# A change to a kernel

A Trainium2 kernel in Tile for eight cores. Each change is traced through the code before it is run; then its result is given, and at the end why.

## The inputs

From the reference program:

~~~python
D_MODEL = 1024
BATCH = 1
SEQ = 512
DEPTH = 2
GROUP_WIDTH = D_MODEL // 4
N_GROUP_HEADS = 4
HEAD_DIM = GROUP_WIDTH // N_GROUP_HEADS
SC_KERNEL = 3
CF_KERNEL = 31
FFN_KERNEL = 3
MOBA_BLOCK = 256
MOBA_TOPK = 3
QUERY_BLOCK = 128
ROPE_THETA = 500000.0
ROPE_DIM = HEAD_DIM // 4
MLA_Q_RANK = 3 * GROUP_WIDTH // 2
MLA_KV_RANK = GROUP_WIDTH // 2
MLA_NOPE_DIM = HEAD_DIM
MLA_ROPE_DIM = HEAD_DIM // 2
MLA_V_DIM = HEAD_DIM
D_FF = ((8 * D_MODEL // 3 + 127) // 128) * 128
EPS = 1e-6
NEG = -1e30
SC_COLS = 3 * GROUP_WIDTH
CF_COLS = 2 * GROUP_WIDTH
MOBA_COLS = 3 * GROUP_WIDTH
MLA_COLS = MLA_Q_RANK + MLA_KV_RANK + MLA_ROPE_DIM
IN_COLS = SC_COLS + CF_COLS + MOBA_COLS + MLA_COLS
SPLITS = (SC_COLS, SC_COLS + CF_COLS, SC_COLS + CF_COLS + MOBA_COLS)
MIX_WIDTH = 4 * GROUP_WIDTH
kernel_name = "hybrid_parallel_conv_moba_mla_block"
_drawn_inputs = setup_float32
def setup_float32(seed: int = 0) -> dict:
    key = jax.random.key(0)
    ks = jax.random.split(key, 20)
    f32 = jnp.float32
    def nrm(k, shape, scale):
        return jax.random.normal(k, shape, f32) * scale
    def gain(k, shape):
        return 1.0 + 0.02 * jax.random.normal(k, shape, f32)
    L = DEPTH
    return {
        "x": jax.random.normal(ks[0], (BATCH, SEQ, D_MODEL), f32),
        "norm_mix_pre": gain(ks[1], (L, D_MODEL)),
        "norm_mix_post": gain(ks[2], (L, D_MODEL)),
        "norm_ffn_pre": gain(ks[3], (L, D_MODEL)),
        "norm_ffn_post": gain(ks[4], (L, D_MODEL)),
        "w_in": nrm(ks[5], (L, D_MODEL, IN_COLS), D_MODEL ** -0.5),
        "conv_a": nrm(ks[6], (L, SC_KERNEL, GROUP_WIDTH), SC_KERNEL ** -0.5),
        "conv_b": nrm(ks[7], (L, CF_KERNEL, GROUP_WIDTH), CF_KERNEL ** -0.5),
        "conv_b_bias": nrm(ks[8], (L, GROUP_WIDTH), 0.01),
        "ln_b_gain": gain(ks[9], (L, GROUP_WIDTH)),
        "ln_b_bias": nrm(ks[10], (L, GROUP_WIDTH), 0.01),
        "mla_q_norm": gain(ks[11], (L, MLA_Q_RANK)),
        "mla_kv_norm": gain(ks[12], (L, MLA_KV_RANK)),
        "w_uq": nrm(ks[13], (L, MLA_Q_RANK, N_GROUP_HEADS * (MLA_NOPE_DIM + MLA_ROPE_DIM)), MLA_Q_RANK ** -0.5),
        "w_ukv": nrm(ks[14], (L, MLA_KV_RANK, N_GROUP_HEADS * (MLA_NOPE_DIM + MLA_V_DIM)), MLA_KV_RANK ** -0.5),
        "w_out": nrm(ks[15], (L, MIX_WIDTH, D_MODEL), MIX_WIDTH ** -0.5),
        "w_ffn_up": nrm(ks[16], (L, D_MODEL, 2 * D_FF), D_MODEL ** -0.5),
        "conv_ffn": nrm(ks[17], (L, FFN_KERNEL, 2 * D_FF), FFN_KERNEL ** -0.5),
        "w_ffn_down": nrm(ks[18], (L, D_FF, D_MODEL), D_FF ** -0.5),
    }
def setup_float32(seed=0):
    import zlib
    import numpy as np
    out = dict(_drawn_inputs(seed))
    spreads = {}
    factors = {'norm_ffn_post': 3.274,
     'conv_b_bias': 4.33,
     'ln_b_gain': 10.462,
     'ln_b_bias': 35.045,
     'mla_q_norm': 8.0,
     'mla_kv_norm': 8.0}
    for name, (base, spread) in spreads.items():
        noise = np.random.default_rng([zlib.crc32(name.encode()), seed]).standard_normal(out[name].shape)
        drawn = base * np.exp(spread * noise) if base else spread * noise
        out[name] = __import__('jax').numpy.asarray(drawn.astype(out[name].dtype))
    for name, factor in factors.items():
        out[name] = (out[name] * factor).astype(out[name].dtype)
    return out
def setup_inputs():
    return {k: jnp.asarray(v).astype(jnp.bfloat16) for k, v in setup_float32(0).items()}
~~~

## The kernel

This version passes the check below. Parts that the changes do not touch are left out, as marked.

~~~python
import numpy as np
import ml_dtypes
from concourse import bass, mybir
BF = mybir.dt.bfloat16
F32 = mybir.dt.float32
F16 = mybir.dt.float16
ALU = mybir.AluOpType
ACT = mybir.ActivationFunctionType
AX = mybir.AxisListType
G8 = [list(range(8))]
ALLX = ("core_a", "core_b", "hbm")
HEADX = ("core_a", "core_b")
D = 1024
S = 512
# ... lines 15 to 28 left out
def _tables():
# ... lines 30 to 45 left out
    own = [rows[:, s, :].reshape(-1) for s in range(2)]
# ... lines 47 to 60 left out
    tm = np.concatenate([np.stack(mt), np.stack(mq2)], axis=2)
    return dict(
        tf=np.ascontiguousarray(tf).astype(np.float16),
        tm=np.ascontiguousarray(tm).astype(ml_dtypes.bfloat16),
    )
def kernel(tc, ins, outs):
    nc = tc.nc
    V, A, P, T = nc.vector, nc.scalar, nc.gpsimd, nc.tensor
    out = outs[0]
    import contextlib
    es = contextlib.ExitStack()
    with es:
        es.enter_context(tc.manual_schedule())
        cst = es.enter_context(tc.sbuf_pool(name="cst", bufs=1))
        wk = es.enter_context(tc.sbuf_pool(name="wk", bufs=1))
        rot2 = es.enter_context(tc.sbuf_pool(name="rot2", bufs=2))
        pmm = es.enter_context(tc.psum_pool(name="pmm", bufs=4))
        psm = es.enter_context(tc.psum_pool(name="psm", bufs=1))
        pac = es.enter_context(tc.psum_pool(name="pac", bufs=1))
        pwm = es.enter_context(tc.psum_pool(name="pwm", bufs=1))
        def mmt(shape=(128, 512), dt=F32, name="mm"):
            return pmm.tile(list(shape), dt, name=name, tag="mm")
# ... lines 83 to 85 left out
                for h in range(2)
            ]
        def smt(shape, dt=F32, name="sm"):
            return psm.tile(list(shape), dt, name=name, tag="sm")
        pidS = nc.sync.partition_id()
# ... lines 91 to 96 stand in the diff
        nc.sync.dma_start(out=xin[:], in_=ins["x"][0, :, :])
        stN = cst.tile([16, 128], BF, name="stN")
        nc.scalar.dma_start(out=stN[:], in_=ins["norm_mix_pre"][:, :].rearrange("l (k p) -> (l k) p", p=128))
        stQ = cst.tile([8, 128], BF, name="stQ")
        nc.scalar.dma_start(out=stQ[0:6, :], in_=ins["mla_q_norm"][:, :].rearrange("l (k p) -> (l k) p", p=128))
        nc.scalar.dma_start(out=stQ[6:8, :], in_=ins["mla_kv_norm"][:, :])
        A.preload_act_table_set("natural_log_exp_and_others")
        ident = cst.tile([128, 128], BF, name="ident")
# ... lines 105 to 110 stand in the diff
        stL = cst.tile([4, 256], BF, name="stL")
        stF = cst.tile([12, 352], BF, name="stF")
        ones = cst.tile([128, 128], BF, name="ones")
        V.memset(ones[:], 1.0)
        nJ = cst.tile([128, 128], BF, name="nJ")
        V.memset(nJ[:], -1.0 / 256)
        cen = cst.tile([128, 128], BF, name="cen")
        V.tensor_tensor(out=cen[:], in0=ident[:], in1=nJ[:], op=ALU.add)
        nid = cst.tile([128, 128], BF, name="nid")
        V.tensor_scalar(nid[:], ident[:], -1.0, None, ALU.mult)
# ... lines 121 to 124 left out
        W = []
        for l in range(L):
            w = {}
            w["T"] = cst.tile([128, 8, 3, 128], BF, name=f"wT{l}")
# ... lines 129 to 134 left out
            W.append(w)
        hS = pidS // 2
        def gate(dst, src):
            P.tensor_copy(dst, src)
        def load_m(l):
# ... lines 140 to 162 stand in the diff
            w = W[l]
            V.tensor_copy(w["M"][:, :, 544:560], w["M"][:, :, 528:544])
            V.tensor_copy(w["M"][:, :, 560:576], w["M"][:, :, 512:528])
        def rot_uq(l):
            w = W[l]
            V.tensor_copy(w["UQ"][:, :, 96:112], w["UQ"][:, :, 80:96])
            V.tensor_copy(w["UQ"][:, :, 112:128], w["UQ"][:, :, 64:80])
        def load_out(l):
            w = W[l]
            wo = ins["w_out"][l, :, :]
# ... lines 173 to 177 left out
        def load_up(l):
            w = W[l]
            wu = ins["w_ffn_up"][l, :, :].rearrange("(k p) n -> p k n", p=128)
            nc.sync.dma_start(out=w["U"][:, :, 0:352], in_=wu[:, :, bass.ds(pidS * 352, 352)])
            nc.sync.dma_start(out=w["U"][:, :, 352:704], in_=wu[:, :, bass.ds(pidS * 352 + 2816, 352)])
        def load_down(l):
            w = W[l]
            wd = ins["w_ffn_down"][l, :, :]
            nc.sync.dma_start(out=w["D"][:, 0:2, :], in_=wd[0:256, :].rearrange("(t p) n -> p t n", p=128))
            nc.sync.dma_start(out=w["D"][0:96, 2, :], in_=wd[256:352, :])
        tabf = cst.tile([128, 1920], F16, name="tabf")
        tabm = cst.tile([128, 320], BF, name="tabm")
        def load_tabf():
            nc.sync.dma_start(out=tabf[64:128, :], in_=dr["tf"][bass.ds(pidS, 1), :, :].rearrange("a p f -> (a p) f"))
        kt = tabf[:, 0:1088]
        cq = tabf[:, 1088:1600]
        mq = tabf[:, 1600:1856]
        mr = tabf[:, 1856:1920]
# ... lines 196 to 208 stand in the diff
            T.transpose(out=xtp[:, k, :], in_=xin[:, 128 * k : 128 * k + 128], identity=ident[0:64, 0:64])
        colsN = cst.tile([128, 16], F32, name="colsN")
        tp = smt([128, 16], BF, name="tpn")
        T.transpose(out=tp[:], in_=stN[:], identity=ident[0:16, 0:16])
        V.tensor_copy(colsN[:], tp[:])
        colsQ = cst.tile([128, 8], F32, name="colsQ")
        identh = cst.tile([128, 128], F16, name="identh")
        colsB = cst.tile([128, 48], F32, name="colsB")
        def gcol(n, l):
            t, o = (colsN, 8 * l) if n == 0 else (colsB, 16 * (n - 1) + 8 * l)
            return t[:, o : o + 8].unsqueeze(2).to_broadcast([128, 8, 64])
        xs = rot2.tile([128, 8, 64], BF, name="xs", tag="xs")
# ... lines 221 to 234 stand in the diff
        colsL = cst.tile([128, 2, 4], F32, name="colsL")
        def prep_colsA():
            tp = smt([128, 8], BF, name="tpq")
            T.transpose(out=tp[:], in_=stQ[:], identity=ident[0:8, 0:8])
            V.tensor_copy(colsQ[:], tp[:])
            tp = smt([64, 70], BF, name="tpa")
            T.transpose(out=tp[:], in_=stA[:], identity=ident[0:70, 0:70])
# ... lines 242 to 247 left out
            V.tensor_copy(identh[:], ident[:])
        def prep_late():
            stL2 = cst.tile([4, 2, 128], BF, name="stL2")
            V.tensor_copy(stL2[:].rearrange("q b (r p) -> q b r p", r=8), stL[:].rearrange("q (r b p) -> q b r p", r=8, b=2))
            tp = smt([128, 2, 4], BF, name="tpl")
            for b in range(2):
                T.transpose(out=tp[:, b, :], in_=stL2[:, b, :], identity=ident[0:4, 0:4])
            V.tensor_copy(colsL[:], tp[:])
            tf = smt([128, 3, 12], BF, name="tpf")
            for t in range(3):
                kt_ = 128 if t < 2 else 96
                T.transpose(out=tf[0:kt_, t, :], in_=stF[:, 128 * t : 128 * t + kt_], identity=ident[0:12, 0:12])
            V.tensor_copy(colsF[:, 0:2, :], tf[:, 0:2, :])
            V.tensor_copy(colsF[0:96, 2, :], tf[0:96, 2, :])
            tp = smt([128, 48], BF, name="tpb")
            T.transpose(out=tp[:], in_=stB[:], identity=ident[0:48, 0:48])
            V.tensor_copy(colsB[:], tp[:])
        Dg = []
        for l in range(L):
            Dg.append(dict(
                ff=cst.tile([128, 9, 128], BF, name=f"dff{l}"),
                ca=cst.tile([32, 3, 32], BF, name=f"dca{l}"),
# ... lines 270 to 274 left out
                E.tensor_scalar(Dg[l]["ca"][:, tap, :], ident[0:32, 0:32], colsA[0:32, 3 * l + tap : 1 + 3 * l + tap], None, ALU.mult)
            for m in range(8):
                E.tensor_scalar(Dg[l]["cb"][:, m, :], id4[:], colsC[:, l, m : m + 1], None, ALU.mult)
        def prep_ff(l, lo, hi, E):
            for i in range(lo, hi):
                half, t = divmod(i, 3)
# ... lines 281 to 288 left out
        vpad = cst.tile([32, 514], F16, name="vpad")
# ... lines 290 to 294 left out
        Vm = cst.tile([128, 4, 128], BF, name="Vm")
        VM = cst.tile([128, 4, 128], BF, name="VM")
# ... lines 297 to 306 left out
        def warm(n, cols=128):
            for _ in range(n):
                T.matmul(out=wsc[:, 0:cols], lhsT=ident[:], rhs=ones[:, 0:cols], start=True, stop=True)
# ... lines 310 to 318 left out
        class RstdX:
            def __init__(s, x):
                s.x = x
                s.sq = rot2.tile([128, 8, 64], BF, name="sq", tag="sq")
            def square(s, h):
                hs = slice(4 * h, 4 * h + 4)
                A.activation(out=s.sq[:, hs, :], in_=s.x[:, hs, :], func=ACT.Square)
            def sum(s):
                s.ps = smt([128, 64])
                colsum(s.sq, range(8), s.ps[:], 8)
            def keep(s):
                s.v = wk.tile([128, 64], F32, name="ssq")
                V.tensor_copy(s.v[:], s.ps[:])
            def rstd(s):
                r = rot2.tile([128, 64], F32, name="r", tag="r")
                rstd_of(r[:], s.ps[:], 1024)
                return r
        def post(x, yps, n, l, nxt):
# ... lines 337 to 341 left out
            if nxt is not None:
                xa = wk.tile([128, 8, 64], F32, name="xa", tag="xgm0" if nxt[0] else "xgf0")
                V.tensor_tensor(out=xa[:], in0=x[:], in1=gcol(*nxt), op=ALU.mult)
            for h in range(2):
                A.activation(out=sq[:, H[h], :], in_=yps[h], func=ACT.Square)
                V.tensor_tensor(out=yg[:, H[h], :], in0=yps[h], in1=gcol(n, l)[:, H[h], :], op=ALU.mult)
            warm(5)
            colsum(sq, range(0, 4), ps[:], 8)
            warm(3)
# ... lines 351 to 354 left out
            xs = rot2.tile([128, 8, 64], F16 if nxt == (0, 1) else BF, name="xs", tag="xs")
# ... lines 356 to 358 left out
            for h in range(2):
                if nxt is not None:
                    V.tensor_tensor(out=yn[:, H[h], :], in0=yg[:, H[h], :], in1=gcol(*nxt)[:, H[h], :], op=ALU.mult)
            for h in range(2):
                V.tensor_tensor(out=yn[:, H[h], :], in0=yn[:, H[h], :], in1=bc(r[:])[:, H[h], :], op=ALU.mult)
                V.tensor_tensor(out=xs[:, H[h], :], in0=xa[:, H[h], :], in1=yn[:, H[h], :], op=ALU.add)
            if nxt is not None:
                for h in range(2):
# ... lines 367 to 384 stand in the diff
            return xg[k // 4][:, :, 64 * (k % 4) : 64 * (k % 4) + 64]
        offs = [0, 256, 448, 576]
        class Attn:
            def __init__(s, qT, kT, Vt, scale, Y2, ob, rc):
                s.qT, s.kT, s.Vt, s.scale, s.Y2, s.ob = qT, kT, Vt, scale, Y2, ob
                s.diag = wk.tile([128, 2, 128], BF, name=f"diag{ob}")
                s.pT = wk.tile([128, 640], BF, name=f"pT{ob}")
                s.rc = rc
            def smax(s, t):
                N = 256 * (t + 1)
                sp = mmt(name="sp")
                T.matmul(out=sp[:, 0:N], lhsT=s.qT[:, 128 * t : 128 * t + 128], rhs=s.kT[:, 0:N], start=True, stop=False)
                T.matmul(out=sp[:, N - 256 : N], lhsT=ident[:], rhs=mskS, start=False, stop=True)
                m = rot2.tile([128, 1], F32, name="mx", tag="mx")
                V.reduce_max(out=m[:], in_=sp[:, 0:N], axis=AX.X)
                A.activation(out=s.diag[:, t, :], in_=nid[:], func=ACT.Copy, scale=m[:])
            def probs(s, gi):
                g = ((0, 1), (2, 3))[gi]
                st = mmt(name="st")
                g0 = offs[g[0]]
                for kb in g:
# ... lines 406 to 415 stand in the diff
                s.ov = mmt((128, 256), name="ov")
                for kb in range(4):
                    q0 = 64 * kb
                    T.matmul(out=s.ov[:, q0:256], lhsT=s.Vt[:, kb, :], rhs=s.pT[:, offs[kb] : offs[kb] + 256 - q0],
                             start=(kb == 0), stop=(kb == 3))
            def norm(s):
                ob, db = s.ob, 64 - s.ob
                rc = s.rc[ob : ob + 64, :]
                A.activation(out=rc, in_=s.ov[db : db + 64, :], func=ACT.Ln)
                A.activation(out=rc, in_=rc, func=ACT.Exp, scale=-1.0)
# ... lines 426 to 436 stand in the diff
            Ep = {}
            def proj(t, ks):
                if t not in Ep:
                    Ep[t] = mmt()
                for k in ks:
                    T.matmul(out=Ep[t][:].rearrange("p (r m) -> p r m", r=8), lhsT=w["T"][:, k, t, :], rhs=xk(xg, k), start=(k == 0), stop=(k == 7))
            def evict(t):
                e = wk.tile([128, 512], F16, name=f"E{t}")
                V.tensor_tensor(out=e[:], in0=Ep[t][:], in1=rgf, op=ALU.mult)
# ... lines 446 to 453 left out
            def zsum():
                for k in range(3):
                    T.matmul(out=zps[:, 0, :], lhsT=ones[:], rhs=csq[:, k, :], start=(k == 0), stop=(k == 2))
                T.matmul(out=zps[:, 1, :], lhsT=ones[:], rhs=csq[:, 3, :], start=True, stop=True)
# ... lines 458 to 460 left out
            kr = wk.tile([128, 64], F16, name="kr")
            def zgain():
                V.tensor_tensor(out=k1[64:96, :], in0=zm[64:96, 4, :], in1=mr[64:96, :], op=ALU.mult)
                V.tensor_tensor(out=k2[64:96, :], in0=zm[96:128, 4, :], in1=mr[96:128, :], op=ALU.mult)
                V.tensor_tensor(out=zg[:, 0:3, :], in0=zm[:, 0:3, :], in1=colsQ[:, 3 * l : 3 * l + 3].unsqueeze(2).to_broadcast([128, 3, 64]), op=ALU.mult)
                V.tensor_scalar(zg[:, 3, :], zm[:, 3, :], colsQ[:, 6 + l : 7 + l], None, ALU.mult)
            lnq = wk.tile([128, 2, 64], F32, name="lnq")
            rq = wk.tile([128, 2, 64], F32, name="rq")
# ... lines 469 to 479 stand in the diff
                    hs = slice(4 * h, 4 * h + 4)
                    V.tensor_tensor(out=h16[:, hs, :], in0=xgf[:, hs, :], in1=bc(r[:])[:, hs, :], op=ALU.mult)
                rot_in(0)
                prep_colsA()
                prep_conv(0, V)
                warm(10)
                own_down(h16)
                A.activation(out=csq[:], in_=zm[:, 0:4, :], func=ACT.Square)
                warm(6)
# ... lines 489 to 491 left out
                A.activation(out=lnq[:, 0, :], in_=zps[:, 0, :], func=ACT.Ln, scale=1.0 / 384, bias=epsc[:])
                A.activation(out=lnq[:, 1, :], in_=zps[:, 1, :], func=ACT.Ln, scale=1.0 / 128, bias=epsc[:])
            else:
                def rfn():
                    rs.square(0)
                    own_down(xs)
                    A.activation(out=csq[:], in_=zm[:, 0:4, :], func=ACT.Square)
                    rs.square(1)
                    warm(6)
                    zsum()
                    warm(2)
                    rs.sum()
                    zgain()
                    rs.keep()
                    return rs.rstd()
                xg, rg, r = gather_x(xs, rfn, "m", F16)
                rgf = rg[:].rearrange("p r m -> p (r m)")
                proj(1, range(8))
                ms = wk.tile([128, 2, 64], F32, name="ms")
                for i, n in enumerate((384, 128)):
                    V.scalar_tensor_tensor(out=ms[:, i, :], in0=rs.v[:], scalar=n * EPS / 1024, in1=zps[:, i, :], op0=ALU.mult, op1=ALU.add)
# ... lines 513 to 524 left out
            kg = wk.tile([128, 512], F16, name="kg")
            with tc.collective(replica_groups=G8, shared_outs=[mg[:], mkv[:], kg[64:96, :]], sems=1) as cc:
                i1 = cc.remote_dma_broadcast_einops(kg[64:96, :], kr[64:96, :], remote_sem=cc.sems[0], repeat="R p m -> S p (R m)")
                i1 += cc.remote_dma_broadcast_einops(mkv[:], m1[:, 3, :], remote_sem=cc.sems[0], repeat="R p m -> S p (R m)")
                i1 += cc.remote_dma_broadcast_einops(mg[:], m1[:, 0:3, :].rearrange("p k m -> p (k m)"), remote_sem=cc.sems[0], repeat="R p f -> S p R f")
                cc.wait_inc(cc.sems[0], i1, acquire=[mg[:], mkv[:], kg[64:96, :]])
# ... lines 531 to 535 left out
            E2 = evict(1)
# ... lines 537 to 539 left out
            A.activation(out=th[32:64, :], in_=gl[32:64, :], func=ACT.Exp, scale=-1.0)
            A.activation(out=th[32:64, :], in_=th[32:64, :], func=ACT.Ln, bias=1.0)
            A.activation(out=th[32:64, :], in_=th[32:64, :], func=ACT.Exp, scale=-1.0)
            E1 = evict(0)
            rk = mmt(name="rk")
            T.matmul(out=rk[64:128, :], lhsT=kt[64:128, 1024:1088], rhs=E2[64:128, :], start=True, stop=True)
            proj(2, range(8))
            rq_ = mmt(name="rqp")
            T.matmul(out=rq_[64:128, :], lhsT=kt[64:128, 1024:1088], rhs=E1[64:128, :], start=True, stop=True)
            t2 = wk.tile([128, 512], BF, name="t2", tag="t2")
            kT = wk.tile([128, 512], F16, name="kT", tag="kT")
            V.tensor_tensor(out=kT[64:128, :], in0=E2[64:128, :], in1=kt[64:128, 0:512], op=ALU.mult)
            V.tensor_tensor(out=t2[64:128, :], in0=rk[64:128, :], in1=kt[64:128, 512:1024], op=ALU.mult)
            V.tensor_tensor(out=kT[64:128, :], in0=kT[64:128, :], in1=t2[64:128, :], op=ALU.add)
            V.tensor_tensor(out=ush[0:32, 30:542], in0=E1[32:64, :], in1=th[32:64, :], op=ALU.mult)
            for j in range(1, 4):
                if j == 3:
                    V.tensor_copy(ush[32 * j : 32 * j + 32, 30 - j : 542 - j], ush[0:32, 30:542])
                else:
                    A.copy(out=ush[32 * j : 32 * j + 32, 30 - j : 542 - j], in_=ush[0:32, 30:542])
            q2 = wk.tile([128, 256], BF, name="q2")
            qT = wk.tile([128, 256], F16, name="qT")
            V.tensor_tensor(out=own256(qT[64:128, :]), in0=own(E1[64:128, :]), in1=own256(cq[64:128, 0:256]), op=ALU.mult)
            V.tensor_tensor(out=own256(q2[64:128, :]), in0=own(rq_[64:128, :]), in1=own256(cq[64:128, 256:512]), op=ALU.mult)
            V.tensor_tensor(out=qT[64:128, :], in0=qT[64:128, :], in1=q2[64:128, :], op=ALU.add)
            E3 = evict(2)
            qp = mmt(name="qp")
            for j in range(3):
                T.matmul(out=qp[:].rearrange("p (r m) -> p r m", r=8), lhsT=w["UQ"][:, j, :], rhs=mg[:, :, 64 * j : 64 * j + 64], start=(j == 0), stop=(j == 2))
            kp = mmt(name="kp")
            T.matmul(out=kp[0:64, :], lhsT=w["UKV"][:, 0:64], rhs=mkv[:], start=True, stop=True)
            A.copy(out=kg[0:64, :], in_=kp[0:64, :])
# ... lines 572 to 584 stand in the diff
            Y1b = wk.tile([64, 512], F16, name="Y1b")
            A.activation(out=Y1b[32:64, :], in_=cp2[32:64, :], func=ACT.Identity, bias=colsA[32:64, 68 + l : 69 + l])
            y1b = wk.tile([128, 2, 64], F16, name="y1b")
            with tc.collective(replica_groups=G8, shared_outs=[y1b[:]], sems=1) as cc:
                i1 = cc.remote_dma_broadcast_einops(y1b[:], Y1b[32:64, :], remote_sem=cc.sems[0], rearrange="R (a p) (S m) -> S (R p) a m", sizes=dict(a=2))
# ... lines 590 to 634 stand in the diff
            rstd_of(rl[:], lps, 256)
            xz = wk.tile([128, 2, 64], F32, name="xz")
            tl = wk.tile([128, 2, 64], F32, name="tl")
            for a in range(2):
                V.scalar_tensor_tensor(out=xz[:, a, :], in0=xc[:, a, :], scalar=colsL[:, a, l : l + 1], in1=rl[:], op0=ALU.mult, op1=ALU.mult)
# ... lines 640 to 642 left out
            ma.norm()
            A.activation(out=tl[:], in_=tl[:], func=ACT.Exp, scale=-1.0)
            ml.norm()
            y2g = wk.tile([128, 8, 32], F16, name="y2g")
            with tc.collective(replica_groups=G8, shared_outs=[y2g[:]], sems=1) as cc:
                i1 = cc.remote_dma_broadcast_einops(y2g[:], Y2[:], remote_sem=cc.sems[0], rearrange="R p (S i) -> S p R i")
                cc.wait_inc(cc.sems[0], i1, acquire=[y2g[:]])
            A.activation(out=tl[:], in_=tl[:], func=ACT.Ln, bias=1.0)
            A.activation(out=tl[:], in_=tl[:], func=ACT.Exp, scale=-1.0)
            yb = wk.tile([128, 2, 64], F16, name="yb")
            V.tensor_tensor(out=yb[:], in0=xz[:], in1=tl[:], op=ALU.mult)
            yps = acc2("yps")
            def wo(kk, j, rhs):
                T.matmul(out=yps[j // 4][:, j % 4, :], lhsT=w["O"][:, kk, 128 * j : 128 * j + 128], rhs=rhs,
                         start=(kk == 0 and j % 4 == 0), stop=(kk == 7), skip_group_check=True)
            for kk in range(2):
                for j in range(8):
                    wo(kk, j, y1g[:, kk, :])
            warm(16)
# ... lines 662 to 668 left out
        def ffn(x, xs, l):
            w = W[l]
            rs = RstdX(x)
            order = [3, 0, 4, 1, 5, 2]
            ups = {}
            def up_mm(i, ks):
                half, t = divmod(i, 3)
                kt_ = 128 if t < 2 else 96
                if i not in ups:
                    ups[i] = mmt()
                c0 = 352 * half + 128 * t
                for k in ks:
# ... lines 681 to 698 stand in the diff
            act = wk.tile([128, 3, 512], BF, name="act")
            tgs = {}
# ... lines 701 to 707 stand in the diff
                kt_ = 128 if t < 2 else 96
                if half == 0:
                    cp = mmt(name="cps")
                    for tap in range(3):
                        T.matmul(out=cp[0:kt_, :], lhsT=Dg[l]["ff"][0:kt_, 3 * i + tap, 0:kt_], rhs=U[i][0:kt_, tap : tap + 512], start=(tap == 0), stop=(tap == 2))
                    tgs[t] = rot2.tile([128, 512], F16, name="tg", tag="tg")
                    A.activation(out=tgs[t][0:kt_, :], in_=cp[0:kt_, :], func=ACT.Silu)
                    V.tensor_tensor(out=act[0:kt_, t, :], in0=tgs[t][0:kt_, :], in1=cvs[t][0:kt_, :], op=ALU.mult)
                else:
                    cv = rot2.tile([128, 512], F16, name="cv", tag="cv")
                    col = lambda tap: colsF[0:kt_, t, 6 + 3 * l + tap : 7 + 3 * l + tap]
                    V.tensor_scalar(cv[0:kt_, :], U[i][0:kt_, 0:512], col(0), None, ALU.mult)
                    for tap in (1, 2):
                        V.scalar_tensor_tensor(out=cv[0:kt_, :], in0=U[i][0:kt_, tap : tap + 512], scalar=col(tap), in1=cv[0:kt_, :], op0=ALU.mult, op1=ALU.add)
                    cvs[t] = cv
            up(order[0])
            for n in range(1, 6):
                up(order[n])
                conv(order[n - 1])
                if l == 0 and n < 4:
                    prep_ff(1, n - 1, n, A)
            PJ = [[0, 1], [2, 3], [4, 5], [6], [7]]
            pg = [wk.tile([128, 8, len(p), 64], BF, name=f"pg{i}") for i, p in enumerate(PJ)]
            PT = [wk.tile([128, len(p), 512], BF, name=f"PT{i}", tag=f"PT{i % 2}" if i < 3 else ("kT" if i == 3 else "t2")) for i, p in enumerate(PJ)]
            fps = acc2("fps")
            dps = {}
            def down(j, ts):
                if j not in dps:
                    dps[j] = mmt(name="dp")
                for t in ts:
                    kt_ = 128 if t < 2 else 96
                    T.matmul(out=dps[j][:], lhsT=w["D"][0:kt_, t, 128 * j : 128 * j + 128], rhs=act[0:kt_, t, :], start=(t == 0), stop=(t == 2))
            down(0, (0, 1))
            conv(order[5])
# ... lines 742 to 747 stand in the diff
            incs = []
# ... lines 749 to 755 stand in the diff
                            A.copy(out=PT[i][:, jj, :], in_=dps[j][:])
                    incs.append(cc.remote_dma_broadcast_einops(pg[i][:], PT[i][:], remote_sem=cc.sems[i], rearrange="R p j (S m) -> S p R j m"))
                for i in range(len(PJ)):
# ... lines 759 to 770 stand in the diff
        ops = [pac.tile([64, 512], BF, name=f"op{h}", tag=f"ac{h}") for h in range(2)]
        orow = wk.tile([64, 1024], BF, name="orow", tag="xrow")
        for k in range(8):
            T.transpose(out=ops[k // 4][:, 128 * (k % 4) : 128 * (k % 4) + 128], in_=xs[:, k, :], identity=ident[:])
        V.tensor_copy(orow[:, 0:512], ops[0][:])
        A.copy(out=orow[:, 512:1024], in_=ops[1][:])
        ogs = [wk.tile([64, 8, 256], BF, name=f"og{i}", tag=f"xg{'mf'[i // 2]}{i % 2}") for i in range(4)]
        with tc.collective(replica_groups=G8, shared_outs=[o[:] for o in ogs], sems=4) as cc:
            for i in range(4):
                i1 = cc.remote_dma_broadcast_einops(ogs[i][:], orow[:, 256 * i : 256 * i + 256], remote_sem=cc.sems[i], repeat="R p f -> S p R f")
            for i in range(4):
                cc.wait_inc(cc.sems[i], i1, acquire=[ogs[i][:]])
        for i in range(4):
            nc.sync.dma_start(out=out[0, :, 256 * i : 256 * i + 256].rearrange("(r p) c -> p r c", p=64), in_=ogs[i][:])
~~~

## The check

Each version is built for the chip and then run in the instruction-level simulator with its race detector on. The run must end, and the outputs must be finite and agree with the reference within bounds. A version can fail by a data race, a semaphore race, a deadlock, NaN or inf, wrong values, a read of memory that it has not written, or a refusal by the build. The simulator fills memory that was never written with NaN and refuses most reads of bytes that still belong to an earlier tile. Tile gives a tile its slot at its first write; tiles of one tag take their slots in the order in which the code first writes them, while other ready work may be reordered; a deadlock over slots is found when the kernel is built.

## Change 1, to the kernel above

~~~diff
--- before.py
+++ after.py
@@ -91,6 +91,7 @@
         pidG = nc.gpsimd.partition_id()
         pidV = nc.vector.partition_id()
         parV = pidV % 2
+        parA = nc.scalar.partition_id() % 2
         tb = _tables()
         dr = {k: nc.inline_tensor(v, name="tab_" + k) for k, v in tb.items()}
         xin = wk.tile([64, 1024], BF, name="xin", tag="xrow")
@@ -105,6 +106,10 @@
         P.memset(ident[:], 0.0)
         P.affine_select(out=ident[:], in_=ident[:], compare_op=ALU.not_equal, fill=1.0, base=0,
                         pattern=[[-1, 128]], channel_multiplier=1)
+        xg0 = [wk.tile([128, 8, 256], BF, name=f"xgm{h}", tag=f"xgm{h}") for h in range(2)]
+        rg0 = wk.tile([128, 8, 64], F32, name="rgm", tag="rgm")
+        es0 = contextlib.ExitStack()
+        cc0 = es0.enter_context(tc.collective(replica_groups=G8, shared_outs=[xg0[0][:], xg0[1][:], rg0[:]], sems=3))
         stA = cst.tile([70, 64], BF, name="stA")
         V.memset(stA[:], 0.0)
         stB = cst.tile([48, 128], BF, name="stB")
@@ -140,23 +145,20 @@
             w = W[l]
             wi = ins["w_in"][l, :, :].rearrange("(k p) n -> p k n", p=128)
             nc.sync.dma_start(out=w["M"][:, :, 0:544], in_=wi[:, :, 2048:2592])
-        def load_in(l):
-            w = W[l]
+        def load_t(l, t):
             wi = ins["w_in"][l, :, :].rearrange("(k p) n -> p k n", p=128)
-            if l:
-                load_m(l)
-            else:
-                gate(w["T"][0:1, 0, 1, 0:1], xs[0:1, 0, 0:1])
             sp = [
-                (1, 0, 32, 512, 32), (1, 32, 32, 1024, 32), (1, 64, 64, 1536, 64),
-                (0, 0, 32, 0, 32), (0, 32, 32, 768, 32), (0, 64, 64, 1280, 64),
-                (2, 0, 64, 1792, 64), (2, 64, 32, 256, 32),
+                [(0, 32, 0, 32), (32, 32, 768, 32), (64, 64, 1280, 64)],
+                [(0, 32, 512, 32), (32, 32, 1024, 32), (64, 64, 1536, 64)],
+                [(0, 64, 1792, 64), (64, 32, 256, 32)],
             ]
-            for t, c0, n, off, st in sp:
+            for c0, n, off, st in sp[t]:
                 nc.sync.dma_start(
-                    out=w["T"][:, :, t, c0 : c0 + n],
+                    out=W[l]["T"][:, :, t, c0 : c0 + n],
                     in_=wi[:, :, bass.ds((pidS if st == 32 else hS) * st + off, n)],
                 )
+        def load_u(l):
+            w = W[l]
             nc.sync.dma_start(out=w["UQ"][:, :, 0:96], in_=ins["w_uq"][l, :, :].rearrange("(k p) n -> p k n", p=128))
             nc.sync.dma_start(out=w["UKV"][:], in_=ins["w_ukv"][l, :, :])
         def rot_in(l):
@@ -196,13 +198,6 @@
         mskT = tabm[:, 0:64]
         mskS = tabm[:, 64:320]
         load_m(0)
-        load_tabf()
-        nc.gpsimd.dma_start(out=stA[6:68, 0:32], in_=ins["conv_b"][:, :, :].rearrange("l t c -> (l t) c"))
-        nc.gpsimd.dma_start(out=stA[0:6, 0:32], in_=ins["conv_a"][:, :, :].rearrange("l t c -> (l t) c"))
-        nc.gpsimd.dma_start(out=stA[68:70, 32:64], in_=ins["conv_b_bias"][:, :])
-        for n, nm in enumerate(["norm_mix_post", "norm_ffn_pre", "norm_ffn_post"]):
-            nc.gpsimd.dma_start(out=stB[16 * n : 16 * n + 16, :],
-                                in_=ins[nm][:, :].rearrange("l (k p) -> (l k) p", p=128))
         x = rot2.tile([128, 8, 64], F32, name="x", tag="x")
         xtp = pac.tile([128, 8, 64], BF, name="xtp", tag="ac0")
         for k in range(8):
@@ -221,14 +216,19 @@
         for h in range(2):
             hs = slice(4 * h, 4 * h + 4)
             V.tensor_tensor(out=xs[:, hs, :], in0=xtp[:, hs, :], in1=gcol(0, 0)[:, hs, :], op=ALU.mult)
+            inc0 = cc0.remote_dma_broadcast_einops(
+                xg0[h][:], xs[:, hs, :].rearrange("p k m -> p (k m)"), remote_sem=cc0.sems[h], repeat="R p f -> S p R f")
+        gate(W[0]["T"][0:1, 0, 1, 0:1], xs[0:1, 0, 0:1])
+        load_t(0, 1)
+        load_t(0, 0)
+        load_tabf()
+        nc.gpsimd.dma_start(out=stA[6:68, 0:32], in_=ins["conv_b"][:, :, :].rearrange("l t c -> (l t) c"))
+        nc.gpsimd.dma_start(out=stA[0:6, 0:32], in_=ins["conv_a"][:, :, :].rearrange("l t c -> (l t) c"))
+        nc.gpsimd.dma_start(out=stA[68:70, 32:64], in_=ins["conv_b_bias"][:, :])
+        for n, nm in enumerate(["norm_mix_post", "norm_ffn_pre", "norm_ffn_post"]):
+            nc.gpsimd.dma_start(out=stB[16 * n : 16 * n + 16, :],
+                                in_=ins[nm][:, :].rearrange("l (k p) -> (l k) p", p=128))
         V.tensor_copy(x[:], xtp[:])
-        load_in(0)
-        nc.sync.dma_start(out=tabm[:], in_=dr["tm"][bass.ds(pidS, 1), :, :].rearrange("a p f -> (a p) f"))
-        cf = ins["conv_ffn"][:, :, :].rearrange("l t n -> (l t) n")
-        for half in range(2):
-            nc.sync.dma_start(out=stF[6 * half : 6 * half + 6, :], in_=cf[:, bass.ds(pidS * 352 + 2816 * half, 352)])
-        nc.sync.dma_start(out=stL[0:2, :], in_=ins["ln_b_gain"][:, :])
-        nc.sync.dma_start(out=stL[2:4, :], in_=ins["ln_b_bias"][:, :])
         colsA = cst.tile([64, 70], F32, name="colsA")
         colsC = cst.tile([128, 2, 8], F32, name="colsC")
         colsF = cst.tile([128, 3, 12], F32, name="colsF")
@@ -367,18 +367,18 @@
                     V.tensor_tensor(out=yg[:, H[h], :], in0=yg[:, H[h], :], in1=bc(r[:])[:, H[h], :], op=ALU.mult)
                     V.tensor_tensor(out=xn[:, H[h], :], in0=x[:, H[h], :], in1=yg[:, H[h], :], op=ALU.add)
             return xn, xs
-        def gather_x(xs, rfn, nm, dt=BF):
-            xg = [wk.tile([128, 8, 256], dt, name=f"xg{nm}{h}", tag=f"xg{nm}{h}") for h in range(2)]
-            rg = wk.tile([128, 8, 64], F32, name=f"rg{nm}")
+        def gather_x(xs, rfn, nm, dt=BF, xg=None):
+            xg = xg or [wk.tile([128, 8, 256], dt, name=f"xg{nm}{h}", tag=f"xg{nm}{h}") for h in range(2)]
+            rg = wk.tile([128, 8, 64], F32, name=f"rg{nm}", tag=f"rg{nm}")
             with tc.collective(replica_groups=G8, shared_outs=[xg[0][:], xg[1][:], rg[:]], sems=3) as cc:
                 for h in range(2):
                     inc = cc.remote_dma_broadcast_einops(
                         xg[h][:], xs[:, 4 * h : 4 * h + 4, :].rearrange("p k m -> p (k m)"),
                         remote_sem=cc.sems[h], repeat="R p f -> S p R f")
+                for h in range(2):
+                    cc.wait_inc(cc.sems[h], inc, acquire=[xg[h][:]])
                 r = rfn()
                 inc2 = cc.remote_dma_broadcast_einops(rg[:], r[:], remote_sem=cc.sems[2], repeat="R p f -> S p R f")
-                for h in range(2):
-                    cc.wait_inc(cc.sems[h], inc, acquire=[xg[h][:]])
                 cc.wait_inc(cc.sems[2], inc2, acquire=[rg[:]])
             return xg, rg, r
         def xk(xg, k):
@@ -406,10 +406,14 @@
                     q0 = 64 * kb
                     o0 = offs[kb] - g0
                     n = 256 - q0
-                    T.matmul(out=st[:, o0 : o0 + n], lhsT=s.kT[:, 128 * kb : 128 * kb + 128], rhs=s.qT[:, q0:256], start=True, stop=False)
-                    T.matmul(out=st[:, o0 : o0 + 64], lhsT=ident[:], rhs=mskT, start=False, stop=False)
-                    dd = s.diag[:].rearrange("p a b -> p (a b)")
-                    T.matmul(out=st[:, o0 : o0 + n], lhsT=ones[:], rhs=dd[:, q0:256], start=False, stop=True)
+                    T.matmul(out=st[:, o0 : o0 + n], lhsT=s.kT[:, 128 * kb : 128 * kb + 128], rhs=s.qT[:, q0:256], start=(kb == g[0]), stop=False, skip_group_check=True)
+                    T.matmul(out=st[:, o0 : o0 + 64], lhsT=ident[:], rhs=mskT, start=False, stop=False, skip_group_check=True)
+                dd = s.diag[:].rearrange("p a b -> p (a b)")
+                for kb in g:
+                    q0 = 64 * kb
+                    o0 = offs[kb] - g0
+                    n = 256 - q0
+                    T.matmul(out=st[:, o0 : o0 + n], lhsT=ones[:], rhs=dd[:, q0:256], start=False, stop=True, skip_group_check=True)
                 n = sum(256 - 64 * kb for kb in g)
                 A.activation(out=s.pT[:, g0 : g0 + n], in_=st[:, 0:n], func=ACT.Exp, scale=float(s.scale))
             def pv(s):
@@ -426,11 +430,13 @@
                 V.tensor_tensor(out=s.Y2[ob : ob + 64, :], in0=s.ov[ob : ob + 64, :], in1=rc, op=ALU.mult)
         def own(ap):
             return ap.rearrange("p (s h i) -> p s h i", s=8, h=2)[:, :, bass.ds(parV, 1), :]
+        def ownA(ap):
+            return ap.rearrange("p (s h i) -> p s h i", s=8, h=2)[:, :, bass.ds(parA, 1), :]
         def own256(ap):
             return ap.rearrange("p (s o i) -> p s o i", s=8, o=1)
         def mixer(x, xs, l):
             w = W[l]
-            rs = RstdX(x)
+            rs = RstdX(x) if l else None
             zm = pac.tile([128, 512], F32, name="zm", tag="ac0")[:, 0:320].rearrange("p (j m) -> p j m", j=5)
             csq = wk.tile([128, 4, 64], BF, name="csq")
             zps = mmt((128, 2, 64), name="zps")
@@ -469,11 +475,7 @@
             if l == 0:
                 xgf = wk.tile([128, 8, 64], F32, name="xgf", tag="yg")
                 V.tensor_tensor(out=xgf[:], in0=x[:], in1=gcol(0, l), op=ALU.mult)
-                rs.square(0)
-                rs.square(1)
-                warm(34)
-                rs.sum()
-                xg, rg, r = gather_x(xs, rs.rstd, "m")
+                xg, rg, r = xg0, rg0, r0
                 rgf = rg[:].rearrange("p r m -> p (r m)")
                 h16 = wk.tile([128, 8, 64], F16, name="h16")
                 for h in range(2):
@@ -572,13 +574,24 @@
             QM = wk.tile([96, 256], F16, name="QM")
             u1 = wk.tile([128, 256], F32, name="u1")
             u2 = wk.tile([128, 256], F32, name="u2")
-            V.tensor_copy(own256(QM[0:64, :]), own(qp[0:64, :]))
+            A.copy(out=own256(QM[0:64, :]), in_=ownA(qp[0:64, :]))
             V.tensor_tensor(out=own256(u1[64:96, :]), in0=own(qp[64:96, :]), in1=own256(mq[64:96, :]), op=ALU.mult)
             V.tensor_tensor(out=own256(u2[64:96, :]), in0=own(qp[96:128, :]), in1=own256(mq[96:128, :]), op=ALU.mult)
             V.tensor_tensor(out=QM[64:96, :], in0=u1[64:96, :], in1=u2[64:96, :], op=ALU.add)
             vp2 = mmt((128, 4, 64), name="vp2")
             for kb in range(4):
                 T.matmul(out=vp2[:, kb, :], lhsT=mkv[:, 128 * kb : 128 * kb + 128], rhs=w["UKV"][:, 64:128], start=True, stop=True)
+            vp = mmt((128, 4, 64), F16, name="vp")
+            for kb in range(4):
+                T.transpose(out=vp[:, kb, :], in_=E3[0:64, 128 * kb : 128 * kb + 128], identity=identh[0:64, 0:64])
+            A.copy(out=VM[:, :, 64:128], in_=vp2[:])
+            A.copy(out=Vm[:, :, 0:64], in_=vp[:])
+            Y2 = wk.tile([128, 256], F16, name="Y2")
+            rc = wk.tile([128, 256], F32, name="rc")
+            ma = Attn(qT[64:128, :], kT[64:128, :], Vm, 64 ** -0.5, Y2, 0, rc)
+            ml = Attn(QM[0:96, :], kg[0:96, :], VM, 96 ** -0.5, Y2, 64, rc)
+            ma.smax(0)
+            ma.smax(1)
             cp2 = mmt(name="cp2")
             for m in range(8):
                 T.matmul(out=cp2[32:64, :], lhsT=Dg[l]["cb"][:, m, :], rhs=ush[:, 4 * m : 4 * m + 512], start=(m == 0), stop=(m == 7))
@@ -590,45 +603,34 @@
                 cc.wait_inc(cc.sems[0], i1, acquire=[y1b[:]])
             gate(w["U"][0:1, 0, 0:1], Y1b[32:33, 0:1])
             load_up(l)
-            vp = mmt((128, 4, 64), F16, name="vp")
-            for kb in range(4):
-                T.transpose(out=vp[:, kb, :], in_=E3[0:64, 128 * kb : 128 * kb + 128], identity=identh[0:64, 0:64])
-            A.copy(out=VM[:, :, 64:128], in_=vp2[:])
-            A.copy(out=Vm[:, :, 0:64], in_=vp[:])
-            Y2 = wk.tile([128, 256], F16, name="Y2")
-            rc = wk.tile([128, 256], F32, name="rc")
-            ma = Attn(qT[64:128, :], kT[64:128, :], Vm, 64 ** -0.5, Y2, 0, rc)
-            ml = Attn(QM[0:96, :], kg[0:96, :], VM, 96 ** -0.5, Y2, 64, rc)
-            ma.smax(0)
-            ma.smax(1)
-            V.tensor_tensor(out=vpad[:, 2:514], in0=E1[0:32, :], in1=E2[0:32, :], op=ALU.mult)
             ml.smax(0)
             ml.smax(1)
             if l == 0:
                 prep_late()
-            Y1 = wk.tile([32, 512], F16, name="Y1")
-            cp = mmt(name="cp")
-            for tap in range(3):
-                T.matmul(out=cp[64:96, :], lhsT=Dg[l]["ca"][:, tap, :], rhs=vpad[:, tap : tap + 512], start=(tap == 0), stop=(tap == 2))
-            V.tensor_tensor(out=Y1[0:32, :], in0=cp[64:96, :], in1=E3[64:96, :], op=ALU.mult)
-            ma.probs(0)
-            ma.probs(1)
-            ml.probs(0)
-            ml.probs(1)
-            y1g = wk.tile([128, 2, 64], F16, name="y1g")
-            with tc.collective(replica_groups=G8, shared_outs=[y1g[:]], sems=1) as cc:
-                i1 = cc.remote_dma_broadcast_einops(y1g[:], Y1[:], remote_sem=cc.sems[0], rearrange="R (a p) (S m) -> S (R p) a m", sizes=dict(a=2))
-                cc.wait_inc(cc.sems[0], i1, acquire=[y1g[:]])
             xcp = smt([128, 3, 64], name="xcp")
             xc = xcp[:, 0:2, :]
             lps = xcp[:, 2, :]
             for a in range(2):
                 for b in range(2):
                     T.matmul(out=xc[:, a, :], lhsT=(cen if a == b else nJ)[:], rhs=y1b[:, b, :], start=(b == 0), stop=(b == 1))
+            ma.probs(0)
+            ma.probs(1)
             xq = wk.tile([128, 2, 64], BF, name="xq")
             A.activation(out=xq[:], in_=xc, func=ACT.Square)
             for a in range(2):
                 T.matmul(out=lps, lhsT=ones[:], rhs=xq[:, a, :], start=(a == 0), stop=(a == 1))
+            V.tensor_tensor(out=vpad[:, 2:514], in0=E1[0:32, :], in1=E2[0:32, :], op=ALU.mult)
+            Y1 = wk.tile([32, 512], F16, name="Y1")
+            ml.probs(0)
+            cp = mmt(name="cp")
+            for tap in range(3):
+                T.matmul(out=cp[64:96, :], lhsT=Dg[l]["ca"][:, tap, :], rhs=vpad[:, tap : tap + 512], start=(tap == 0), stop=(tap == 2))
+            V.tensor_tensor(out=Y1[0:32, :], in0=cp[64:96, :], in1=E3[64:96, :], op=ALU.mult)
+            ml.probs(1)
+            y1g = wk.tile([128, 2, 64], F16, name="y1g")
+            with tc.collective(replica_groups=G8, shared_outs=[y1g[:]], sems=1) as cc:
+                i1 = cc.remote_dma_broadcast_einops(y1g[:], Y1[:], remote_sem=cc.sems[0], rearrange="R (a p) (S m) -> S (R p) a m", sizes=dict(a=2))
+                cc.wait_inc(cc.sems[0], i1, acquire=[y1g[:]])
             ma.pv()
             ml.pv()
             rl = wk.tile([128, 64], F32, name="rl")
@@ -681,18 +683,24 @@
                     T.matmul(out=ups[i][0:kt_, :].rearrange("p (r m) -> p r m", r=8), lhsT=w["U"][:, k, c0 : c0 + kt_], rhs=xk(xg, k), start=(k == 0), stop=(k == 7))
             rs.square(0)
             rs.square(1)
-            warm(20)
-            rs.sum()
+            warm(24)
             def rfn():
+                up_mm(order[0], range(0, 4))
+                rs.sum()
+                up_mm(order[0], range(4, 8))
                 r = rs.rstd()
                 A.preload_act_table_set("silu_and_others")
                 return r
-            xg, rg, r = gather_x(xs, rfn, "f")
+            xg = [wk.tile([128, 8, 256], BF, name=f"xgf{h}", tag=f"xgf{h}") for h in range(2)]
+            xg, rg, r = gather_x(xs, rfn, "f", xg=xg)
             rgf = rg[:].rearrange("p r m -> p (r m)")
             gate(w["D"][0:1, 0, 0:1], xg[0][0:1, 0, 0:1])
             load_down(l)
             if l == 0:
-                load_in(1)
+                load_m(1)
+                for t in (1, 0, 2):
+                    load_t(1, t)
+                load_u(1)
                 load_out(1)
                 prep_conv(1, V)
                 prep_ff(0, 0, 3, A)
@@ -701,7 +709,8 @@
             cvs = {}
             def up(i):
                 kt_ = 128 if i % 3 < 2 else 96
-                up_mm(i, range(8))
+                if i != order[0]:
+                    up_mm(i, range(8))
                 V.tensor_tensor(out=U[i][0:kt_, 2:514], in0=ups[i][0:kt_, :], in1=rgf[0:kt_, :], op=ALU.mult)
             def conv(i):
                 half, t = divmod(i, 3)
@@ -742,6 +751,7 @@
             A.preload_act_table_set("natural_log_exp_and_others")
             down(1, (0, 1))
             down(2, (0, 1))
+            down(3, (0, 1))
             if l == 0:
                 rot_in(1)
                 rot_uq(1)
@@ -749,7 +759,7 @@
             with tc.collective(replica_groups=G8, shared_outs=[p[:] for p in pg], sems=len(PJ)) as cc:
                 for i, p in enumerate(PJ):
                     for jj, j in enumerate(p):
-                        down(j, (2,) if j < 3 else (0, 1, 2))
+                        down(j, (2,) if j < 4 else (0, 1, 2))
                         if j % 2:
                             V.tensor_copy(PT[i][:, jj, :], dps[j][:])
                         else:
@@ -759,12 +769,32 @@
                     cc.wait_inc(cc.sems[i], incs[i], acquire=[pg[i][:]])
             for i, p in enumerate(PJ):
                 h, o = divmod(p[0], 4)
-                if i >= 2:
+                if i in (2, 3):
                     warm(5)
                 for R in range(8):
                     T.matmul(out=fps[h][:, o : o + len(p), :], lhsT=ident[:], rhs=pg[i][:, R, :, :],
                              start=(o == 0 and R == 0), stop=(R == 7), skip_group_check=True)
             return post(x, fps, 3, l, (0, 1) if l == 0 else None)
+        rs0 = RstdX(x)
+        rs0.square(0)
+        rs0.square(1)
+        warm(34)
+        rs0.sum()
+        r0 = rs0.rstd()
+        inc1 = cc0.remote_dma_broadcast_einops(rg0[:], r0[:], remote_sem=cc0.sems[2], repeat="R p f -> S p R f")
+        gate(W[0]["T"][0:1, 0, 2, 0:1], r0[0:1, 0:1])
+        load_t(0, 2)
+        load_u(0)
+        nc.sync.dma_start(out=tabm[:], in_=dr["tm"][bass.ds(pidS, 1), :, :].rearrange("a p f -> (a p) f"))
+        cf = ins["conv_ffn"][:, :, :].rearrange("l t n -> (l t) n")
+        for half in range(2):
+            nc.sync.dma_start(out=stF[6 * half : 6 * half + 6, :], in_=cf[:, bass.ds(pidS * 352 + 2816 * half, 352)])
+        nc.sync.dma_start(out=stL[0:2, :], in_=ins["ln_b_gain"][:, :])
+        nc.sync.dma_start(out=stL[2:4, :], in_=ins["ln_b_bias"][:, :])
+        for h in range(2):
+            cc0.wait_inc(cc0.sems[h], inc0, acquire=[xg0[h][:]])
+        cc0.wait_inc(cc0.sems[2], inc1, acquire=[rg0[:]])
+        es0.close()
         for l in range(L):
             x, xs = mixer(x, xs, l)
             x, xs = ffn(x, xs, l)
~~~

### Trace

1. The hunks, in order.
 - A `parA` register on the scalar engine is added.
 - `xg0`, `rg0` and a long-lived collective `cc0` with 3 semaphores appear (tags `xgm0`, `xgm1`, `rgm`).
 - `load_in` is split into `load_t` and `load_u`; the `load_tabf`, `stA`, `stB`, `tabm`, `stF` and `stL` loads move later.
 - Two `xs` sends go out on `cc0.sems[h]`.
 - `gather_x` takes `xg` and waits before `rfn`.
 - `probs` has one `start` per bank.
 - `ownA` is new, and layer 0's `rs` is None.
 - The `QM` copy goes to ScalarE; `vp`, `smax`, `xcp` and `vpad` move within the mixer.
 - In the FFN, `up_mm(order[0])` runs inside `rfn`, and `down(3, (0, 1))` is issued early.
 - A `rs0`/`cc0` tail precedes the layer loop.

2. `parA`. `A.copy(out=own256(QM[0:64, :]), in_=ownA(qp[0:64, :]))` uses a ScalarE register on a ScalarE instruction. The view of 512 columns is (8, 2, 32), the picked half gives [64, 8, 1, 32], and `own256` of 256 columns gives the same shape. ScalarE may read PSUM at an element-aligned address; the offset is 0 or 32 fp32. The output is F16 in SBUF, so the 4-byte PSUM write rule is not touched. VectorE writes only `QM[64:96]`, so the two engines fill different partitions.

3. First gather. Does every byte of `xg0` and `rg0` have a writer and a wait before its reader? The sends use `cc0.sems[0]` and `[1]` from `xs[:, hs, :]`, issued after each half's `tensor_tensor`. `rg0` is sent from `r0` on `sems[2]`. Three `wait_inc` calls with `acquire` precede `es0.close()`, and the mixer reads `xg0` only afterwards. `inc0` holds the second send's count, but both halves have equal shape and each semaphore receives one send, so the value is right for both. No other collective opens between entry and close.

4. Could `cc0` block itself? `r0` needs `x`, two squares, `warm(34)`, `rs0.sum()` and `rstd`; none of these reads `xg0`. The sends therefore precede the waits on every core, and no core's send depends on a peer's data.

5. Moved loads. `gate(W[0]["T"][0:1, 0, 1, 0:1], ...)` writes an element that the first piece of `load_t(0, 1)`, columns 0 to 31, overwrites. The second gate writes `T[.., 2, 0]`, overwritten by columns 0 to 63 of `load_t(0, 2)`. The three lists cover columns 0..127 for t=0 and t=1; t=2 covers 0..95, as the old list did. `stA` still follows its memset and is read in `prep_colsA`, inside the mixer. `stL`, `stF` and `stB` are read in `prep_late`, and `tabm` first in the mixer. All are traced before the loop, and Tile orders the reads. For l=1, `load_m(1)`, three `load_t` calls and `load_u(1)` reproduce the old `load_in(1)`.

6. `rs = RstdX(x) if l else None`. The printed uses of `rs` in the mixer (`rs.square`, `rs.sum`, `rs.keep`, `rs.v`, `rs.rstd`) all sit in the `else` branch, which is l=1. Lines 489-491 and 513-524 are not printed. `r0` sits in tag `r` of a two-slot pool and its last printed read is `h16`. The `sm` slot of `rs0.ps` is freed by `rstd`, before `prep_colsA` asks for it.

7. `gather_x`. The old order sent `rg` before waiting for `xg`; now `rg` waits behind `xg`. Is there a cycle? Both `xg` sends come first on all cores, so every `xg` wait can be met; then `rfn` runs and `rg` goes out. In the FFN, `up_mm(order[0], range(0, 4))` reads the list bound to `xg` just before the call, which is the list passed in. The `acquire=[xg[h][:]]` wait precedes it in the trace. k=0 starts and k=7 stops; `rs.sum()` in between writes the `psm` bank, not the `mm` bank. `up(order[0])` then skips its second `up_mm`, so nothing is added twice.

8. `probs`. Does the dropped `start` lose a sum? For gi=0, kb=0 writes columns 0..255 with `start=True`, clearing the written bits of the whole bank, as the Trainium skill's PSUM page states. The mask adds on 0..63. kb=1 writes 256..447 without `start`: its bits are clear, so it overwrites and sets them; its mask adds on 256..319. Then `ones` with `dd` adds on 0..255 and 256..447. For gi=1 the columns are 0..127 and 128..191. No later `start` falls in the bank before the Exp, whose n is 448 or 192. The sums match the old ones.

9. Mixer slots, four `mm` banks. The order from `proj(2)` is Ep2, rq_, qp, kp, vp2, vp, sp, sp, cp2, sp, sp, st, st, st, cp, st, ov, ov. vp2 follows Ep2 by four and `evict(2)` is earlier. vp needs rq_, read by `q2` earlier. The first sp needs qp, whose three readers precede `vp2`. The second sp needs kp, copied to `kg`. cp2 needs vp2, and the `VM` copy now precedes it. The third sp needs vp, copied to `Vm`. Each later tile likewise finds its predecessor's reader already traced. No cycle even under rotation.

10. `xcp` now comes before `ma.probs`. Its slot follows `prep_late`'s tiles, which are copied out. No `smt` tile comes between it and its printed readers, `xq`, `rl` and `xz`. Its matmuls wait for `y1b`, whose sends depend on `cp2`, earlier on TensorE. `Y1` is sent later, and nothing needed by `y1b` waits on it. `vpad` is still written before the `cp` matmuls.

11. `down(3, (0, 1))`. The order is dps0, cps, dps1, dps2, dps3, with four banks. dps0, dps1 and dps2 must remain until their t=2 part, which TensorE runs after dps3's first matmuls. Under a strict rotation dps3 would want dps0's bank, and that would deadlock. Tile, however, hands slots from a pool of free ones. `cps` has its only reader in `A.activation(out=tgs[t]..., in_=cp..., func=ACT.Silu)`, traced inside `conv(order[5])`, so its bank is free. All six `ups` banks were read by `up` before. Live are exactly four: dps0 to dps3. That Silu needs `cps` only, so no wait returns to TensorE. In the loop `j < 4` gives j=3 only t=2; j=4 takes its bank after the copy of dps0.

12. `warm` counts and `i in (2, 3)` touch only the `wsc` scratch. No new SBUF buffer is added: `xg0` is 4096 bytes per partition under an existing tag, and `rgm` is shared with layer 1.

13. Weighing. No fault follows from the printed lines. The riskiest new access is dps3's first write with three partial sums live; the Silu read of `cps`, traced before it, supplies the fourth bank. Next is kb=1's write without `start`, closed by `start=(kb == g[0])` on a disjoint column range. Unseen lines using layer 0's `rs` remain a small doubt. The forecast is a pass.

Verdict before the run: it passes the check (chance of passing: 82 in 100).

### Result

The version passed the check.

## Why change 1 passed

A near version deadlocked:

~~~text
concourse.bass_interp.DeadlockException: Deadlock detected!
Tile tpl_607 (needed by I-608, InstMatmult from kernel.py::254) is waiting for a slot of tag 'sm' of pool 'psm' (bufs=1); all of that tag's slots are held by xcp_579.
If the tiles on a line above must be live at the same time, raise bufs= for their tag or give some of them another tag.
Core 0, ins I-609, InstMatmult from kernel.py::254 deadlocked waiting for instruction I-608, InstMatmult from kernel.py::254 to start in instruction I-609
Core 0, ins I-610, InstTensorCopy from kernel.py::255 deadlocked waiting for instruction I-608, InstMatmult from kernel.py::254 to complete in instruction I-610
[cut]
~~~

From that version to this one (the hunks that bear on the fault; 3 others are left out):

~~~diff
--- before.py
+++ after.py
@@ -606,4 +606,6 @@
             ml.smax(0)
             ml.smax(1)
+            if l == 0:
+                prep_late()
             xcp = smt([128, 3, 64], name="xcp")
             xc = xcp[:, 0:2, :]
@@ -619,6 +621,4 @@
                 T.matmul(out=lps, lhsT=ones[:], rhs=xq[:, a, :], start=(a == 0), stop=(a == 1))
             V.tensor_tensor(out=vpad[:, 2:514], in0=E1[0:32, :], in1=E2[0:32, :], op=ALU.mult)
-            if l == 0:
-                prep_late()
             Y1 = wk.tile([32, 512], F16, name="Y1")
             ml.probs(0)
~~~

The place most easily broken is the single `sm` slot: `psm` is a pool with `bufs=1`, and change 1 opens `xcp = smt([128, 3, 64], name="xcp")` much earlier. From its first matmul, `xcp` holds that slot at least until its last printed reader, `in0=xc[:, a, :]` in the `xz` loop, which stands after both `pv()` calls. Any other `smt` tile first written in between must wait.

In the passing version `prep_late()` stands directly before `xcp`. Its tiles `tpl`, `tpf` and `tpb` are each copied out before the slot is wanted again.

The near version called `prep_late()` after the `xcp` matmuls. Its message says `tpl_607`, needed by I-608, waits for tag 'sm' with "all of that tag's slots" held by `xcp_579`. I-608 and I-609 are the two transposes into `tpl`; I-610 is likely `V.tensor_copy(colsL[:], tp[:])`.

The cycle closes through data: the `xz` instructions that would free `xcp` read `colsL[:, a, l : l + 1]`, which that copy must fill first. The rule on slots comes from the message and from `bufs=1`. Tile found the deadlock while building, so the near version gave no program.

On a chip. No chip run of this version is shown, and a pass in the simulator leaves that open.

The trace in hindsight. The forecast was right, and step 10 decided it: `xcp` follows `prep_late`'s copied-out tiles, with no `smt` tile before its printed readers.

Step 7 is false in "now `rg` waits behind `xg`": `cc.wait_inc` executes nothing by default. In the layer-1 mixer `rfn` reads no `xg`; in the FFN the sum follows matmuls on `xg[0]` on TensorE, so `rg` is held by that half alone.

Step 11 is false in "Silu needs `cps` only": its output is the third tile of tag `tg`, which has two slots, so the first must be free too.

Step 13 ranked `dps3` riskiest, though the near run failed at `sm`. Step 6 rested on left-out lines about layer 0's `rs`; the pass settles that doubt in the simulator, as it does `dps3`.

To carry over. When a tile of a `bufs=1` PSUM tag is opened earlier, list every tile of that tag first written before its last reader, and check whether that reader needs data which passes through one of them or, under `tc.manual_schedule()`, stands on its engine behind an instruction that waits for one of them.
